# A change to a kernel

A Trainium2 kernel in Tile. Each change is traced through the code before it is run; then its result is given, and at the end why.

## The inputs

From the reference program:

~~~python
D_MODEL = 1024
BATCH = 1
SEQ = 256
DEPTH = 2
DEC_BATCH = 8
DEC_SEQ = 8
PAST_LEN = 2048
PAGE_SIZE = 128
N_MIXERS = 2
N_LAYERS_A = (DEPTH + 1) // 2
N_LAYERS_B = DEPTH // 2
EPS = 1e-6
D_A = 2 * D_MODEL
G_A = 8
DG_A = D_A // G_A
CHUNK_A = 128
H_B = 8
DK_B = D_MODEL // 8
DV_B = 2 * D_MODEL // H_B
D_B = H_B * DV_B
QK_B = 2 * H_B * DK_B
PROJ_B = QK_B + 2 * D_B + 2 * H_B
CONV_B = 4
CHUNK_B = 64
F_BIAS_INIT = 3.0
D_FF = 2816
CONV_F = 3
kernel_name = "hybrid_gmlp_mlstm_convffn_step"
_drawn_inputs = setup_inputs
def setup_inputs(seed: int = 0) -> dict:
    key = jax.random.key(seed)
    ks = jax.random.split(key, 32)
    def nrm(k, shape, scale):
        return jax.random.normal(k, shape, jnp.float32) * scale
    return {
        "x_prompt": nrm(ks[0], (BATCH, SEQ, D_MODEL), 1.0),
        "x_sample": nrm(ks[1], (DEC_BATCH, DEC_SEQ, D_MODEL), 1.0),
        "state_mlstm_C": nrm(ks[2], (N_LAYERS_B, DEC_BATCH, H_B, DK_B, DV_B), 0.1),
        "state_mlstm_n": nrm(ks[3], (N_LAYERS_B, DEC_BATCH, H_B, DK_B), 0.5),
        "state_mlstm_m": nrm(ks[4], (N_LAYERS_B, DEC_BATCH, H_B), 1.0),
        "state_mlstm_conv": nrm(ks[5], (N_LAYERS_B, DEC_BATCH, CONV_B - 1, QK_B), 1.0),
        "state_ffn_conv": nrm(ks[6], (DEPTH, DEC_BATCH, CONV_F - 1, D_FF), 1.0),
        "norm_mix_g": 1.0 + nrm(ks[7], (DEPTH, D_MODEL), 0.02),
        "norm_ffn_g": 1.0 + nrm(ks[8], (DEPTH, D_MODEL), 0.02),
        "final_norm_g": 1.0 + nrm(ks[9], (D_MODEL,), 0.02),
        "a_w_in": nrm(ks[10], (N_LAYERS_A, D_MODEL, 2 * D_A), D_MODEL ** -0.5),
        "a_ln_g": 1.0 + nrm(ks[11], (N_LAYERS_A, D_A), 0.02),
        "a_ln_b": nrm(ks[12], (N_LAYERS_A, D_A), 0.02),
        "a_w_s": nrm(ks[13], (N_LAYERS_A, G_A, CHUNK_A, CHUNK_A), CHUNK_A ** -0.5),
        "a_b_s": 1.0 + nrm(ks[14], (N_LAYERS_A, G_A, CHUNK_A), 0.1),
        "a_w_out": nrm(ks[15], (N_LAYERS_A, D_A, D_MODEL), D_A ** -0.5),
        "b_w_in": nrm(ks[16], (N_LAYERS_B, D_MODEL, PROJ_B), D_MODEL ** -0.5),
        "b_conv_w": nrm(ks[17], (N_LAYERS_B, CONV_B, QK_B), CONV_B ** -0.5),
        "b_conv_b": nrm(ks[18], (N_LAYERS_B, QK_B), 0.02),
        "b_bias_i": nrm(ks[19], (N_LAYERS_B, H_B), 0.1),
        "b_bias_f": F_BIAS_INIT + nrm(ks[20], (N_LAYERS_B, H_B), 0.5),
        "b_gn_g": 1.0 + nrm(ks[21], (N_LAYERS_B, D_B), 0.02),
        "b_w_out": nrm(ks[22], (N_LAYERS_B, D_B, D_MODEL), D_B ** -0.5),
        "f_w_up": nrm(ks[23], (DEPTH, D_MODEL, 2 * D_FF), D_MODEL ** -0.5),
        "f_conv_w": nrm(ks[24], (DEPTH, CONV_F, D_FF), CONV_F ** -0.5),
        "f_conv_b": nrm(ks[25], (DEPTH, D_FF), 0.02),
        "f_w_down": nrm(ks[26], (DEPTH, D_FF, D_MODEL), D_FF ** -0.5),
    }
def setup_inputs(seed=0):
    import zlib
    import numpy as np
    out = dict(_drawn_inputs(seed))
    spreads = {}
    factors = {'final_norm_g': 2.845, 'a_ln_g': 2.909, 'a_ln_b': 2.906, 'b_gn_g': 6.943, 'f_conv_b': 3.72}
    for name, (base, spread) in spreads.items():
        noise = np.random.default_rng([zlib.crc32(name.encode()), seed]).standard_normal(out[name].shape)
        drawn = base * np.exp(spread * noise) if base else spread * noise
        out[name] = __import__('jax').numpy.asarray(drawn.astype(out[name].dtype))
    for name, factor in factors.items():
        out[name] = (out[name] * factor).astype(out[name].dtype)
    return out
~~~

## The kernel

This version passes the check below. Parts that the changes do not touch are left out, as marked.

~~~python
from contextlib import ExitStack, contextmanager
import numpy as np
import concourse.bass as bass
import concourse.bacc as bacc
import concourse.tile as tile
from concourse import mybir
from concourse.bass_isa import ReduceOp
from concourse.bass_utils import run_bass_kernel_spmd
F32 = mybir.dt.float32
F32R = mybir.dt.float32r
AF = mybir.ActivationFunctionType
ALU = mybir.AluOpType
MULT, ADD, SUB, MAX = ALU.mult, ALU.add, ALU.subtract, ALU.max
P = 128
EPS = 1e-6
TP = 256
NB, NS = 8, 8
T = TP + NB * NS
D = 1024
KD = D // P
DA = 2048
KA = DA // P
NH = 8
DK = 128
DV = 256
DFF = 2816
KF = DFF // P
CW = DV + 2
HV = 160
TURNED = range(1, NH - 1)
V_MIX, V_FFN, V_FIN, V_GN, V_LG, V_LB, V_CB, V_FB, V_FW, V_CW = 0, 16, 32, 40, 56, 72, 88, 104, 148, 280
NVEC = V_CW + 64
def halves(t):
    return t.rearrange("p (a b) -> p a b", a=2)
def parity(x):
    return x.rearrange("p (b a) -> p a b", a=2)
def weave(t):
    return t.rearrange("p (a b) -> p b a", a=2)
def weave_v(t):
    return t[:, :, :CW // 2].rearrange("p a b -> p b a")
class Net:
    def __init__(self, nc, tc, I, O):
        self.nc, self.tc, self.I, self.O = nc, tc, I, O
    def pin(self, ins):
        self.tc.keep_in_program_order(ins)
    strict = False
    def behind(self, ins, first):
        self.tc.add_manual_dep(ins.ins, first.ins.name, mybir.DependencyInfo(
            mybir.DependencyClass.NoSync, mybir.DependencyReason.DATA), reason="behind")
    def hold(self, ins):
        if self.strict:
            self.pin(ins)
        return ins
    def mm(self, out, lhsT, rhs, start, stop, skip=False):
        self.pin(self.nc.tensor.matmul(out, lhsT, rhs, start=start, stop=stop, skip_group_check=skip))
    def tr(self, out, in_, ident):
        self.pin(self.nc.tensor.transpose(out, in_, ident))
    def mm3(self, out, ah, al, bh, bl, start, stop):
        self.mm(out, ah, bh, start, False)
        self.mm(out, ah, bl, False, False)
        self.mm(out, al, bh, False, stop)
    def weights(self):
        I = self.I
        q = []
        def add(w, b, *groups, k0=0):
            for kn in groups:
                q.append((w, b, k0, kn))
                k0 += kn
        add(I["a_wv"], 0, 4)
# ... lines 70 to 80 left out
        def ffn(l):
            for b in range(2 * KF):
                add(I["f_up"][l], b, 8)
            for b in range(KD):
                add(I["f_dn"][l], b, 8, 7, 7)
# ... lines 86 to 103 left out
    AHEAD, SPLIT_AHEAD = 4, 1
    low_last = False
    EARLY_OUT = {(4, 5): (0, 1), (5, 3): (2,), (5, 5): (3, 4), (6, 3): (5,), (6, 5): (6, 7)}
    def prefetch(self, n, m):
        nc = self.nc
        while len(self.loaded) < min(n, len(self.wq)):
            w, b, k0, kn = self.wq[len(self.loaded)]
            raw = self.wraw.tile([P, 8, P], F32, tag="raw", name="raw")
# ... lines 112 to 119 left out
        while len(self.halved) < min(m, len(self.wq)):
# ... lines 121 to 123 left out
            wh = self.wsp.tile([P, 8, P], F32R, tag="wh", name="wh")
            wl = self.wsp.tile([P, 8, P], F32R, tag="wl", name="wl")
# ... lines 126 to 142 left out
    def behind_split(self):
        with self.tc.issue_after(self.last_split.ins), self.tc.issue_after(self.last_low.ins):
            yield
    def take(self):
        i = self.used
        self.prefetch(i + 1 + self.AHEAD, i + 1 + self.SPLIT_AHEAD)
        self.used += 1
        wl = self.halved[i]
        self.halved[i] = None
        return wl, self.wq[i][3]
    def chunk(self, ps, rhs, first, last, part=None, mid=None):
        if part is None:
            (wh, wl), kn = self.take()
# ... lines 156 to 168 left out
    def block(self, kt, rhs, ps=None, mid=None):
        if ps is None:
            ps = self.psm.tile([P, 512], F32, tag="pm", name="pm")
        done = 0
        while done < kt:
            kn = self.wq[self.used][3]
            self.chunk(ps, lambda k: rhs(done + k), done == 0, done + kn == kt, mid=mid)
            done += kn
        return ps
# ... lines 178 to 201 left out
    def vec(self, c):
        return self.xv[:, c:c + 1] if c < 16 else self.vecs[:, c:c + 1]
    def norm_block(self, m, gcol):
        nc = self.nc
        x, h, l = self.xT[:, m, :], self.xh[:, m, :], self.xl[:, m, :]
        if gcol != V_MIX:
            x, h, l = parity(x), halves(h), halves(l)
        g = self.vec(gcol + m)
        self.hold(nc.scalar.activation(h, x, AF.Copy, scale=g))
        self.hold(nc.vector.scalar_tensor_tensor(l, x, g, h.bitcast(F32), op0=MULT, op1=SUB))
    def square_block(self, m, keep=False):
        nc = self.nc
        x = self.xT[:, m, :]
        if m == 0:
            self.acc = self.tp.tile([P, T], F32, tag="acc", name="acc", bufs=2)
            nc.scalar.activation(self.acc, x, AF.Square)
        else:
            self.sq = self.tp.tile([P, T], F32, tag="sq", name="sq", bufs=2)
            self.sq_made = nc.scalar.activation(self.sq, x, AF.Square)
            if not keep:
                self.acc_made = nc.vector.tensor_tensor(self.acc, self.acc, self.sq, op=ADD)
    def tokens(self, a, t):
        return a[:, (0, P, T - P)[t]:(P, TP, T)[t]]
    def norm_mean(self):
        nc = self.nc
        B = T // 32
        tr = self.tp.tile([P, T], F32, tag="sq", name="trn", bufs=2)
        u = self.tp.tile([P, B], F32, tag="nu", name="nu", bufs=2)
        w = self.tp.tile([64, B], F32, tag="nw", name="nw", bufs=2)
        self.r = self.tp.tile([P, B + 2], F32, tag="nr", name="nr", bufs=2)
# ... lines 232 to 238 left out
    def norm_cols(self, copy):
        r = self.r
        copy(r[:32, T // 32:], r[:32, T // 32 - 2:T // 32])
        self.rc = self.tp.tile([P, 3], F32, tag="rc", name="rc", bufs=2)
        for q in range(4):
            copy(self.rc[32 * q:32 * q + 32], r[:32, q::4])
    def norm_spread(self):
        nc = self.nc
        B = T // 32
        r = self.r[:, :B]
        nc.vector.tensor_copy(r[32:64], r[:32])
        nc.vector.tensor_copy(r[64:], r[:64])
        rb = self.tp.tile([P, T], F32, tag="rb", name="rb", bufs=1)
        self.rb_made = nc.vector.transpose(rb.rearrange("p (j b) -> p j b", b=32), r.unsqueeze(2).to_broadcast([P, B, 32]))
        self.rb = rb
    def x_rhs(self, k):
        return self.xh[:, k, :], self.xl[:, k, :]
    def residual(self, m, ps):
        x = self.xT[:, m, :]
        self.nc.vector.tensor_tensor(x, ps[:, :T], x, op=ADD)
    def residual_norm(self, m, ps, gcol):
        self.residual(m, ps)
        self.norm_block(m, gcol)
        self.square_block(m)
    def split_y(self, yh, yl, y):
        self.split(halves(yh), halves(yl), parity(y))
    def split(self, yh, yl, y):
        self.parts = (self.nc.scalar.copy(yh, y), self.nc.vector.tensor_tensor(yl, y, yh.bitcast(F32), op=SUB))
    def layer_a(self):
        nc, tc, I, O = self.nc, self.tc, self.I, self.O
        with tc.tile_pool(name="ya", bufs=1) as yp, tc.tile_pool(name="la", bufs=1) as lp:
            yh = yp.tile([P, KA, T], F32R, name="yh_a")
            yl = yp.tile([P, KA, T], F32R, name="yl_a")
            v = lp.tile([P, 2, DA], F32, name="v_a")
            vs = lp.tile([P, NH, P], F32, name="v_s")
            st = lp.tile([P, 2, 4, 6], F32, name="st_a")
            sts = lp.tile([P, 8, 6], F32, name="st_s")
            mv = lp.tile([P, 3, 2], F32, name="mv_a")
            ws = lp.tile([P, NH, P], F32, name="ws_a")
            wss = lp.tile([P, NH, P], F32, name="wss_a")
            bs = lp.tile([P, NH, P], F32, name="bs_a")
            rsum = lp.tile([P, NH, P], F32, name="rs_a")
            trit = lp.tile([P, P], F32, name="trit")
            bdt = lp.tile([P, 64], F32, name="bdt")
            xs = lp.tile([P, KD, P], F32R, name="xs_a")
            def x_in(k):
                c = slice(16 + k * T, 16 + k * T + T)
                self.hold(nc.sync.dma_start(self.xv[:, c], I["xv"][:, 2 * P:][:, c]))
            def x_parts(k):
                self.norm_block(k, V_MIX)
                nc.gpsimd.tensor_copy(xs[:, k, :64], self.xh[:, k, TP:T])
                nc.gpsimd.tensor_copy(xs[:, k, 64:], self.xl[:, k, TP:T])
# ... lines 291 to 315 left out
            def group(q, hooks, k=0):
                if q not in vps:
                    pool, tag = (self.psa, "pa") if q % 2 else (self.psm, "pm")
                    vps[q] = [pool.tile([P, 512], F32, tag=tag, name="pv_a") for _ in range(3)]
                self.natural(vps[q], xs, hooks, k)
            folded = {}
            def v_fold(q):
                ps = vps[q]
                tmp = folded[q] = lp.tile([P, 2, P], F32, tag="vs", name="vs_a", bufs=2)
                s4 = ps[2].rearrange("p (a b f) -> p a b f", a=2, b=2)
                for par, r, o in ((0, slice(64, P), slice(0, 64)), (1, slice(0, 64), slice(64, P))):
                    nc.scalar.copy(tmp[r], s4[o, :, par, :])
                    nc.vector.tensor_tensor(tmp[r], s4[r, :, par, :], tmp[r], op=ADD)
            def v_out(q):
                cs = slice(q * 512, (q + 1) * 512)
                if q not in folded:
                    v_fold(q)
                ps, tmp = vps.pop(q), folded.pop(q)
                vq = vs[:, 2 * q:2 * q + 2, :]
                for t, src, vv, out in ((0, ps[0], v[:, 0, cs], st[:, 0, q, :]), (1, ps[1], v[:, 1, cs], st[:, 1, q, :]),
                                        (2, tmp, vq, sts[:, q, :])):
                    nc.scalar.activation(vv, src, AF.Gelu_apprx_tanh, scale=self.rc[:, t:t + 1])
                    nc.vector.bn_stats(out, vv if t < 2 else vv.rearrange("p a f -> p (a f)"))
            def squares():
                with tc.issue_after(self.last_split.ins):
                    for m in range(KD - 4, KD):
                        self.square_block(m)
            def rows_in(k):
                if k + 4 < KD:
                    x_in(k + 4)
                if k + 1 < KD:
                    x_parts(k + 1)
                if k > 3:
                    with tc.issue_after(self.last_split.ins):
                        self.square_block(k - 4)
# ... lines 351 to 360 left out
            def spread():
                with tc.issue_after(low.ins):
                    self.norm_spread()
# ... lines 364 to 367 left out
            ve = lp.tile([P, 3], F32, name="ve_a")
            rs = lp.tile([P, 3], F32, name="rstd_a")
            def v_stats():
                for r, o in ((slice(64, P), slice(0, 64)), (slice(0, 64), slice(64, P))):
                    nc.scalar.copy(sts[r, 4:, :], sts[o, :4, :])
                for t in range(3):
                    nc.vector.bn_aggr(mv[:, t, :], st[:, t] if t < 2 else sts)
                nc.vector.tensor_scalar(ve, mv[:, :, 1], EPS, None, op0=ADD)
                nc.gpsimd.tensor_tensor(rs, ve, self.mhalf.to_broadcast([P, 3]), op=ALU.pow)
                self.ve_made = nc.vector.scalar_tensor_tensor(ve, mv[:, :, 0], -1.0, rs, op0=MULT, op1=MULT)
            def normalise(q):
                for t in range(3):
                    vv = v[:, t, q * 512:(q + 1) * 512] if t < 2 else vs[:, 2 * q:2 * q + 2, :]
                    nc.scalar.activation(vv, vv, AF.Identity, scale=rs[:, t:t + 1], bias=ve[:, t:t + 1])
            gains = []
            def gains_in(q):
                cs = slice(q * 512, (q + 1) * 512)
                gB = lp.tile([P, 512], F32, tag="gB", name="gB", bufs=2)
                bB = lp.tile([P, 512], F32, tag="bB", name="bB", bufs=2)
                for par, r in enumerate((slice(64, P), slice(0, 64))):
                    self.pin(nc.sync.dma_start(gB[r], I["a_ln_g"][par:par + 1, cs].to_broadcast([64, 512])))
                    self.pin(nc.sync.dma_start(bB[r], I["a_ln_b"][par:par + 1, cs].to_broadcast([64, 512])))
                gains.append((gB, bB))
            def v_rows(q):
                cs = slice(q * 512, (q + 1) * 512)
                gB, bB = gains[q]
                halves = (slice(64, P), slice(0, 64))
                with tc.issue_after(self.acc_made.ins):
                    nc.vector.tensor_tensor(gB, gB, vs[:, 4 * q:4 * q + 4, :].rearrange("p a f -> p (a f)"), op=MULT)
                nc.vector.tensor_tensor(bB, bB, gB, op=ADD)
                for par, r in enumerate(halves):
                    nc.sync.dma_start(O["chunk_v"][par, :, cs], bB[r])
            us, ms = {}, {}
            def mix(b):
                g = b // 2
                pm = self.psa.tile([P, 512], F32, tag="pa", name="pmix")
# ... lines 404 to 410 left out
                b2 = lp.tile([P, 1, P], F32, tag="b2", name="b2", bufs=2)
                with tc.issue_after(self.ve_made.ins):
                    nc.vector.scalar_tensor_tensor(b2, rsum[:, g:g + 1, :], self.vec(V_LB + b), bs[:, g:g + 1, :], op0=MULT, op1=ADD)
                y = self.tp.tile([P, T], F32, tag="yf", name="y_a", bufs=2)
# ... lines 415 to 426 left out
            for b in range(16):
# ... lines 428 to 430 left out
                t = lp.tile([P, T], F32, tag="ur", name="ur", bufs=2)
                nc.vector.tensor_tensor(halves(t), parity(ps[:, :T]), halves(self.rb), op=MULT)
                u = lp.tile([P, T], F32, tag="u", name="u", bufs=6)
# ... lines 434 to 453 left out
    def ffn(self, l, gnext):
        nc, tc, I, O = self.nc, self.tc, self.I, self.O
        NPAD = 2 + TP + 10 * NB
        NC = NPAD - 2
        with tc.tile_pool(name=f"yf{l}", bufs=1) as yp, tc.tile_pool(name=f"lf{l}", bufs=1) as lp:
            yh = yp.tile([P, KF, T], F32R, name=f"yh_f{l}")
            yl = yp.tile([P, KF, T], F32R, name=f"yl_f{l}")
            stt = self.fst[l]
            nst = lp.tile([P, KF, 18], F32, name=f"fns{l}")
            pads = []
            for i in range(3):
                pd = lp.tile([P, NPAD], F32, name=f"fpad{l}_{i}")
# ... lines 466 to 468 left out
            def conv(b, ps):
# ... lines 470 to 477 left out
                cv = lp.tile([P, NC], F32, tag="cv", name="fcv", bufs=3)
# ... lines 479 to 482 left out
                gl = lp.tile([P, T], F32, tag="gl", name="fgl", bufs=4)
# ... lines 484 to 487 left out
            def gate(b, ps):
                gl = gls.pop(b)
                y = self.tp.tile([P, T], F32, tag="yf", name="y_f", bufs=2)
                nc.vector.tensor_tensor(y, ps[:, :T], self.rb, op=MULT)
                nc.vector.tensor_tensor(y, y, gl, op=MULT)
                self.split_y(yh[:, b, :], yl[:, b, :], y)
# ... lines 494 to 517 left out
    def final(self, block, lp):
        nc, O = self.nc, self.O
        xg = lp.tile([P, KD, T], F32, name="xg")
        def gain(m, c=slice(0, T)):
            return nc.scalar.activation(xg[:, m, c], self.xT[:, m, c], AF.Copy, scale=self.vec(V_FIN + m))
# ... lines 523 to 527 left out
        ps = block(last)
        x = self.xT[:, last, :]
        sq = self.tp.tile([P, T], F32, tag="sq", name="sq", bufs=2)
        pcs = [self.psa.tile([P, 512], F32, tag="pa", name="pc") for _ in range(3)]
        ms = self.tp.tile([P, 3], F32, tag="ms", name="msf", bufs=2)
        rc = self.tp.tile([P, 3], F32, tag="rc", name="rcf", bufs=2)
        cols = [slice(0, P), slice(P, TP), slice(TP, T)]
        rows = {}
        def turn(t, m0, m1):
            if t not in rows:
                pool, tag = ((self.psm, "pm"), (self.psa, "pa"))[t]
                rows[t] = [pool.tile([P, 512], F32, tag=tag, name="pt") for _ in range(2)]
            for m in range(m0, m1):
                self.tr(rows[t][m // 4][:, m % 4 * P:(m % 4 + 1) * P], xg[:, m, cols[t]], self.ident)
        def power(a, z):
            nc.gpsimd.tensor_tensor(rc[:, a:z], ms[:, a:z], self.mhalf.to_broadcast([P, z - a]), op=ALU.pow)
# ... lines 544 to 558 left out
        y = lp.tile([P, 2, D], F32, name="y_p")
        def out(t, a, z, make):
            b, o = a // 512, a % 512
            self.pin(make(y[:, t, a:z], rows[t][b][:, o:o + z - a], rc[:, t:t + 1]))
            nc.sync.dma_start(O["y"][:, D * t + a:D * t + z], y[:, t, a:z])
# ... lines 564 to 567 left out
        pb = self.psm.tile([P, 512], F32, tag="pm", name="pb")
        self.mm(pb[:, :64], rc[:, 2:3].to_broadcast([P, P]), self.ident[:, 64:], True, True)
        ys = lp.tile([P, KD, 64], F32, name="y_s")
        self.pin(nc.vector.tensor_tensor(ys, xg[:, :, TP:], pb[:, :64].unsqueeze(1).to_broadcast([P, KD, 64]), op=MULT))
        nc.sync.dma_start(O["y"][:, 2 * D:], ys)
    def layer_b(self):
        nc, tc, I, O = self.nc, self.tc, self.I, self.O
        mm, mm3 = self.mm, self.mm3
        NPAD = 3 + TP + 11 * NB
        NC = NPAD - 3
        KSC = DK ** -0.5
        with ExitStack() as ctx:
            lp = ctx.enter_context(tc.tile_pool(name="lb", bufs=1))
            stt, mk = self.bst, self.mk
            nst = lp.tile([P, 16, 27], F32, name="bns")
            gnh = lp.tile([P, 16], F32, name="gnh")
            colsT = lp.tile([P, 3, 96], F32, name="cols")
            X = lp.tile([P, 392], F32R, name="X")
            sel = lp.tile([P, P], F32R, name="sel")
            mo = lp.tile([8, 9], F32, name="mo")
            pads = []
            for i in range(3):
                pd = lp.tile([P, NPAD], F32, name=f"bpad{i}")
                nc.gpsimd.memset(pd[:, 0:3], 0.0)
                pads.append(pd)
            def seg(x):
                return x.rearrange("p (b s) -> p b s", s=NS)
            def pairs(x):
                return x.rearrange("p (j e) -> p j e", e=16)
            def apart(x):
                return x.rearrange("p (j e) -> p j e", e=32)[:, :, :16]
            def sample(x):
                return x[:, TP:NC].rearrange("p (b e) -> p b e", e=11)[:, :, 3:]
            def sample_q(h):
                q = S[h]["q"][0]
                return sample(q) if h < NH - 1 else seg(q[:, TP:T])
            def twice(x):
                return sample(x).unsqueeze(1).to_broadcast([P, 2, NB, NS])
            def gates(rp):
                bif, rst, selr = self.bif, self.rst, self.selr
                RS = rp.tile([P, 384], F32, name="RS")
# ... lines 609 to 611 left out
                def row(name, n=T):
                    return rp.tile([8, n], F32, name=name)
                b, m, aM, g = [row("g" + str(i)) for i in range(4)]
                zi, az = [rp.tile([40, T], F32, name=n) for n in ("zi", "az")]
# ... lines 616 to 619 left out
                pg = self.psa.tile([P, 512], F32, tag="pa", name="pg")
                pz = self.psa.tile([P, 512], F32, tag="pa", name="pz")
                grh, grl = [rp.tile([P, T], F32R, name=n) for n in ("grh", "grl")]
                def shares():
                    for k in range(0, KD, 4):
                        for j in range(4):
                            mm(pg[32 * j:32 * j + 32, :T], self.wg[:, k + j, :], self.xT[:, k + j, :], k == 0, k > 0, skip=True)
                    self.split(grh, grl, pg[:, :T])
                def add_up():
                    for g_ in (grh, grl):
                        mm(pz[:, :T], self.gsum, g_, g_ is grh, g_ is grl)
# ... lines 631 to 666 left out
                ML = M[:, TP + NS - 1::NS]
# ... lines 668 to 695 left out
                pt = self.psm.tile([P, 512], F32, tag="pm", name="pt")
# ... lines 697 to 702 left out
            S = [dict() for _ in range(NH)]
            Y = {}
            def qk_epi(h, j, ps):
# ... lines 706 to 714 left out
                cv = lp.tile([P, NC], F32, tag="cv", name="bcv", bufs=2)
# ... lines 716 to 719 left out
                th = lp.tile([P, NC], F32, tag="th", name="bth", bufs=2)
                s["th"] = nc.scalar.activation(th, cv, AF.Tanh, scale=0.5)
                qs = lp.tile([P, 384], F32, tag="qs", name="qs", bufs=2)
                n = TP if h == NH - 1 else NC
                s["q_"] = nc.vector.scalar_tensor_tensor(qs[:, :n], th[:, :n], 1.0, cv[:, :n], op0=ADD, op1=MULT),
                if n < NC:
                    s["q_"] += nc.vector.scalar_tensor_tensor(seg(qs[:, TP:T]), sample(th), 1.0, sample(cv), op0=ADD, op1=MULT),
                    if j:
                        nc.scalar.copy(qs[:, T:384], qs[:, TP:T])
                        s["ks2"] = qs[:, TP:384]
                nm = "kh" if j else "qh"
                n = P if j else TP
                hh = lp.tile([P, n], F32R, tag=nm, name=nm, bufs=1)
                ll = lp.tile([P, n], F32R, tag=nm + "l", name=nm + "l", bufs=1)
                if j:
                    self.split(hh, ll, qs[:, :n])
                else:
                    self.split_y(hh, ll, qs[:, :n])
                s["hi"] = self.parts[0]
                if j and h < NH - 1:
                    s["ks2"] = lp.tile([P, P], F32, tag="ks2", name="ks2", bufs=2)
                    nc.scalar.copy(s["ks2"].rearrange("p (i b e) -> p i b e", i=2, e=NS), twice(qs))
                    if h in TURNED:
                        turn(h, 0, s["ks2"][:, :64])
                s["qk"[j]] = (qs, hh, ll)
                return self.parts[1]
            def v_epi(h, j, ps):
                vT = lp.tile([P, 384], F32, tag="vT", name="vTb", bufs=2)
                n = TP if h in TURNED else T
                made = nc.scalar.copy(vT[:, :n], ps[:, :n])
                if n == T:
                    made = nc.scalar.copy(vT[:, T:384], ps[:, TP:T])
                if h == 1 and not j:
                    self.behind(S[h]["th"], made)
                if n < T:
                    turn(h, 1 + j, ps[:, TP:T])
                S[h].setdefault("vT", []).append(vT)
            def turn(h, i, x):
                s = S[h]
                if not i:
                    s["kv"] = lp.tile([P, 2, 3, 32], F32, tag="kv", name="kv", bufs=2)
                    s["nat"] = lp.tile([P, 3, P], F32, tag="nat", name="nat", bufs=2)
                s.setdefault("turns", []).append(nc.vector.transpose(s["kv"][:, :, i, :], x))
                a, z = ((0, 1), None, (1, 3))[i] or (0, 0)
                for c in range(2) if z else ():
                    for q in range(0, P, 32):
                        s.setdefault("gathers", []).append(
                            nc.gpsimd.tensor_copy(s["nat"][32 * c:32 * c + 32, a:z, q:q + 32], s["kv"][q:q + 32, c, a:z, :]))
                if not i:
                    nc.gpsimd.tensor_copy(s["nat"][64:, 0, :], s["nat"][:64, 0, :])
            def rows_in(h):
                mb = hp.tile([P, 392], F32, tag="Mb", name="Mb", bufs=3)
                nc.sync.dma_start(mb, I["rows"][h:h + 1, :].to_broadcast([P, 392]))
                S[h]["rows"] = mb
            def scores(h):
# ... lines 775 to 777 left out
                pb = s["rows"] if h else self.psa.tile([P, 512], F32, tag="pa", name="pMb")
                sc = self.psa.tile([P, 512], F32, tag="pa", name="psc")
                mm3(sc[:, :TP], kh, kl, weave(qh), weave(ql), True, True)
                mm(sc[:, TP:384], k[:, P:TP], q[:, P:TP], True, True)
                mm(sc[:, 384:448], s["ks2"], sample_q(h), True, True)
                if not h:
                    mm(pb[:, :392], sel, X, True, True)
                w = hp.tile([P, 448], F32, tag="w", name="w", bufs=1)
# ... lines 786 to 798 left out
                if not h:
                    dec = hp.tile([P, NB], F32, name="dec")
# ... lines 801 to 803 left out
                Pf = hp.tile([P, 448], F32, tag="Pf", name="Pf", bufs=1)
                Ph = hp.tile([P, 384], F32R, tag="Ph", name="Ph", bufs=1)
                Pl = hp.tile([P, 384], F32R, tag="Pl", name="Pl", bufs=1)
# ... lines 807 to 811 left out
                both = Ps.rearrange("p i (j e) -> p i j e", e=32)[:, :, :, :16]
                s["Ps"] = nc.scalar.copy(both[64:], both[:64]), self.parts[1]
                s["P"] = (Ph, Pl, dec)
            def v_nat(h):
                s = S[h]
                n = 2 if h in TURNED else 3
                pv = [self.psa.tile([P, 512], F32, tag="pa", name="pv") for _ in range(n - 1)]
                dsts = [halves(pv[t // 2][:, (t % 2) * DV:(t % 2 + 1) * DV]) for t in range(n)]
                if n < 3:
                    dsts.append(s["nat"][:, 1:])
                for t in range(n):
                    for e in range(2):
                        self.tr(dsts[t][:, e], s["vT"][e][:, t * P:(t + 1) * P], self.ident)
                for t in range(3):
                    dst = dsts[t]
                    sc = self.rc[:, t:t + 1]
                    a = slice(0, P if t < n else 64)
                    made = nc.scalar.activation(vh[a, t, :, :P], dst[a], AF.Copy, scale=sc[a])
                    if t == n:
                        self.behind(made, s["Ps"][0])
                    r, out = (a, vl[:, t, :, :P]) if t < 2 else (slice(64, P) if t < n else a, vh[64:, t, :, :P])
                    low = nc.vector.scalar_tensor_tensor(out, dst[r], sc[r], vh[r, t, :, :P].bitcast(F32), op0=MULT, op1=SUB)
                    if t == 1:
                        self.v_low = low
                    else:
                        self.v_last = low
                if h == 1:
                    for first in S[0]["yh"]:
                        self.behind(first, made)
                nc.scalar.copy(vb[:, :, :P], vh[:, 2, :, :P])
                self.vb_made = nc.scalar.copy(vb[:32, :, :P], vh[32:64, 2, :, :P])
            def v_first(h):
                return nc.scalar.copy(vh[32:64, 2, :, :P], vh[:32, 2, :, :P])
            def k_nat(h):
                s = S[h]
                ks = s["k"][0]
                pool, tag = (self.psm, "pm") if 0 < h < NH - 1 else (self.psa, "pa")
                pk = pool.tile([P, 512], F32, tag=tag, name="pk")
                for t in range(2 if h in TURNED else 3):
                    self.tr(pk[:, t * P:(t + 1) * P], ks[:, t * P:(t + 1) * P] if t < 2 else s["ks2"], self.ident)
                kgh = hp.tile([P, 2, P], F32R, tag="kgh", name="kgh", bufs=1)
                kgl = hp.tile([P, 2, P], F32R, tag="kgl", name="kgl", bufs=1)
                kgs = hp.tile([P, 2, P], F32R, tag="kgs", name="kgs", bufs=1)
                kgz = hp.tile([P, NB, P], F32R, tag="kgz", name="kgz", bufs=1)
                g = colsT[:, 2, 32 + h:33 + h]
                src = s["nat"][:, 0] if h in TURNED else pk[:, 2 * P:3 * P]
                for i, (r, o) in enumerate(((slice(0, 32), slice(32, 64)), (slice(32, 64), slice(0, 32)))):
                    made = nc.scalar.activation(kgs[:, i, :], src, AF.Copy, scale=g)
                    if h in TURNED:
                        self.behind(made, s["Ps"][0])
                    s["ks"] = nc.vector.scalar_tensor_tensor(kgs[o, i, :], src[r], g[r], kgs[r, i, :].bitcast(F32), op0=MULT, op1=SUB)
                s["kg"] = (kgh, kgl, kgs, kgz)
                if h < NH - 1:
                    k_mask(h)
                def prompt():
                    self.kg_parts = []
                    for t in range(2):
                        g = colsT[:, t, 32 + h:33 + h]
                        src = pk[:, t * P:(t + 1) * P]
                        self.kg_parts.append(nc.scalar.activation(kgh[:, t, :], src, AF.Copy, scale=g))
                        self.kg_parts.append(nc.vector.scalar_tensor_tensor(kgl[:, t, :], src, g, kgh[:, t, :].bitcast(F32), op0=MULT, op1=SUB))
                if h < NH - 1:
                    prompt()
                return prompt
            def k_mask(h):
                _, _, kgs, kgz = S[h]["kg"]
                if h == NH - 1:
                    for b in range(NB):
                        self.behind(nc.scalar.activation(kgz[:, b, :], kgs[:, b // 4, :].bitcast(F32), AF.Copy, scale=mk[:, b:b + 1]), self.dn_made)
                    return
                for i in (0, 4):
                    nc.gpsimd.tensor_tensor(kgz[:, i:i + 4, :], kgs[:, i // 4, :].bitcast(F32).unsqueeze(1).to_broadcast([P, 4, P]),
                                            mk[:, i:i + 4].unsqueeze(2).to_broadcast([P, 4, P]), op=MULT)
            def state_in(h):
                S[h].setdefault("C", [])
                for i in range(4) if h else (len(S[h]["C"]),):
                    C0 = lp.tile([P, 2, CW], F32, tag="C0", name="C0", bufs=8)
                    nc.sync.dma_start(C0, I["C0"][h, :, 2 * i:2 * i + 2, :])
                    S[h]["C"].append(C0)
            def inter(h):
                s = S[h]
                s["num2"] = self.psa.tile([P, 512], F32, tag="pa", name="num")
                for c in range(2):
                    for j in range(4):
                        b = 2 * j + c
                        z = NS + 32 * b - NS * c
                        mm(s["num2"][32 * j:32 * j + 32, :CW], Qz[:, z:z + 32], s["C"][j][:, c, :], c == 0, False, skip=True)
            def numer(h):
                s = S[h]
                Ph, Pl, dec = s["P"]
                num = [self.psa.tile([P, 512], F32, tag="pa", name="num") for _ in range(2)] + [s["num2"]]
# ... lines 903 to 912 left out
            def stats(h, between=None):
# ... lines 914 to 918 left out
                for t in range(3):
                    self.dn_made = nc.scalar.activation(dn[:, t:t + 1], num[t][:, DV:DV + 1], AF.Abs)
                    if h == NH - 1:
                        self.behind(self.dn_made, first)
                bst = hp.tile([P, 3, 6], F32, tag="bstat", name="bstat", bufs=1)
                for t in range(3):
                    made = nc.vector.bn_stats(bst[:, t, :], num[t][:, :DV])
                    if h == NH - 1:
                        self.behind(made, self.kg_parts[3])
                    nc.vector.bn_aggr(mv[:, t, :], bst[:, t:t + 1, :])
                rd = hp.tile([P, 3], F32, tag="rd", name="rd", bufs=1)
                nc.vector.tensor_tensor(rd, dn, colsT[:, :, 64 + h], op=MAX)
                t1 = hp.tile([P, 3], F32, tag="t1", name="t1", bufs=1)
                nc.vector.scalar_tensor_tensor(t1, rd, EPS, rd, op0=MULT, op1=MULT)
                self.t_made = nc.vector.scalar_tensor_tensor(t1, t1, 1e-36, mv[:, :, 1], op0=MAX, op1=ADD)
                sl = hp.tile([P, 3], F32, tag="sl", name="sl", bufs=1)
                raised = nc.gpsimd.tensor_tensor(sl, t1, self.mhalf.to_broadcast([P, 3]), op=ALU.pow)
                if h + 1 in TURNED:
                    self.behind(S[h + 1]["turns"][0], self.t_made)
                    self.behind(S[h + 1]["gathers"][0], raised)
                s["norm"] = num, mv, sl
                if between:
                    between()
                    normed(h)
            def normed(h):
                src, mv, sl = S[h].pop("norm")
                nb = hp.tile([P, 3], F32, tag="nb", name="nb", bufs=1)
                made = nc.vector.scalar_tensor_tensor(nb, mv[:, :, 0], -1.0, sl, op0=MULT, op1=MULT)
                if h == NH - 1:
                    self.pin(made)
                for t in range(3):
                    if h == NH - 1 and t:
                        scaled = nc.vector.tensor_scalar(hn[:, t, :], src[t][:, :DV], mv[:, t, 0:1], sl[:, t:t + 1], op0=SUB, op1=MULT)
                        if t == 2:
                            self.behind(scaled, made)
                    else:
                        nc.scalar.activation(hn[:, t, :], src[t][:, :DV], AF.Identity, scale=sl[:, t:t + 1], bias=nb[:, t:t + 1])
                return made
            def state_prompt(h):
                s = S[h]
                kgh, kgl, _, _ = s["kg"]
                pc = self.psa.tile([P, 512], F32, tag="pa", name="pCp")
                for t in range(2):
                    mm3(pc[:, :CW], kgh[:, t, :], kgl[:, t, :], weave_v(vh[:, t]), weave_v(vl[:, t]), t == 0, t == 1)
                Cp = hp.tile([P, CW], F32, tag="Cp", name="Cp", bufs=1)
                nc.scalar.copy(Cp, pc[:, :CW])
                nc.sync.dma_start(O["Cp"][h], Cp)
            def state_sample(h, i, later=False):
# ... lines 967 to 969 left out
                pcs = [pool.tile([P, 512], F32, tag=tag, name="pcs") for pool, tag in
# ... lines 971 to 974 left out
                def update():
                    for u in range(2):
                        b = 2 * i + u
                        made = nc.vector.scalar_tensor_tensor(C0[:, u, :], C0[:, u, :], dec[:, b:b + 1], pcs[u][:, :CW], op0=MULT, op1=ADD)
                    nc.sync.dma_start(O["Cs"][h, :, 2 * i:2 * i + 2, :], C0)
                    return made
                return update if later else update()
            def o_epi(h, j, ps):
                o = lp.tile([P, T], F32, tag="ob", name="o_b", bufs=1)
                made = nc.vector.tensor_tensor(o, ps[:, :T], self.rb, op=MULT)
                th = lp.tile([P, T], F32, tag="tho", name="th_o", bufs=4)
                nc.scalar.activation(th, o, AF.Tanh, scale=0.5)
                S[h].setdefault("o", []).append(th)
                return made
            def finish(h):
                s = S[h]
                yh = hp.tile([P, 2, T], F32R, tag="yhb", name="yhb", bufs=6)
                yl = hp.tile([P, 2, T], F32R, tag="ylb", name="ylb", bufs=6)
                for e in range(2):
                    pt = self.psa.tile([P, 512], F32, tag="pa", name="phn")
# ... lines 995 to 997 left out
                    y = self.tp.tile([P, T], F32, tag="yf", name="y_b", bufs=2)
# ... lines 999 to 1006 left out
                    s.setdefault("yl", []).append(nc.vector.scalar_tensor_tensor(l2, yp, g, h2.bitcast(F32), op0=MULT, op1=SUB))
                    Y[2 * h + e] = (yh[:, e, :], yl[:, e, :])
            def early(h, r):
                for m in self.EARLY_OUT.get((h, r), ()):
                    self.residual(m, self.block(8, lambda k: Y[k]))
            with tc.tile_pool(name="rows", bufs=1) as rp:
                gates(rp)
            hp = ctx.enter_context(tc.tile_pool(name="hb", bufs=1))
            vh = hp.tile([P, 3, 2, HV], F32R, name="vh")
            vl = hp.tile([P, 2, 2, HV], F32R, name="vl")
            vb = hp.tile([P, 2, HV], F32R, name="vb")
            Qz = hp.tile([P, NS + 32 * NB], F32, name="Qz")
            Ps = hp.tile([P, 2, P], F32R, name="Ps")
            hn = hp.tile([P, 3, DV], F32, name="hn")
# ... lines 1021 to 1028 left out
            for i in range(2):
                dns.append(hp.tile([P, 3], F32, name=f"dn{i}"))
                mvs.append(hp.tile([P, 3, 2], F32, name=f"mv{i}"))
            def blk():
                return self.block(KD, self.x_rhs)
            part, done = {}, {}
            def begin(m):
                new = m not in part
                if new:
                    part[m], done[m] = self.psm.tile([P, 512], F32, tag="pm", name="pm"), 8
                n = self.wq[self.used][3]
                self.chunk(part[m], lambda k: Y[done[m] + k], new, False)
                done[m] += n
            for h in range(NH):
# ... lines 1043 to 1045 left out
                if h:
                    ps = S[h].pop("ps") if h == 1 else blk()
                    if h == 2:
                        self.behind(self.last_low, S[1]["Pl"])
                        for low in (*S[0]["yl"], S[1]["ks"]):
                            self.behind(low, self.last_low)
                    qk_epi(h, 0, ps)
                    early(h, 0)
                    ps = blk()
                    if h == 1:
                        self.behind(self.last_split, S[0]["hi"])
                    qk_epi(h, 1, ps)
                    if h == 1:
# ... lines 1059 to 1134 left out
            def between():
                with tc.issue_after(self.t_made.ins):
                    self.prefetch(0, self.used + 2)
                self.behind(self.last_split, self.vb_made)
                o_epi(h, 0, ps)
# ... lines 1140 to 1142 left out
            o_epi(h, 1, self.block(KD, self.x_rhs, self.psa.tile([P, 512], F32, tag="pa", name="pm")))
# ... lines 1144 to 1160 left out
    def run(self):
        nc, tc, I, O = self.nc, self.tc, self.I, self.O
        with tc.tile_pool(name="const", bufs=1) as cp, tc.tile_pool(name="xp", bufs=1) as xp, \
                tc.tile_pool(name="wraw", bufs=4) as wraw, tc.tile_pool(name="wsp", bufs=3) as wsp, \
                tc.tile_pool(name="tp", bufs=2) as tp, \
                tc.tile_pool(name="psm", bufs=3, space=bass.MemoryType.PSUM) as psm, \
                tc.tile_pool(name="psa", bufs=5, space=bass.MemoryType.PSUM) as psa:
            self.wraw, self.wsp, self.tp, self.psm, self.psa = wraw, wsp, tp, psm, psa
            xw = xp.tile([P, 2 * P + 16 + KD * T], F32, name="xT")
            self.w0, self.xv = xw[:, :2 * P].rearrange("p (k e) -> p k e", e=P), xw[:, 2 * P:]
            self.xT = self.xv[:, 16:].rearrange("p (k t) -> p k t", k=KD)
            self.xh = xp.tile([P, KD, T], F32R, name="xh")
            self.xl = xp.tile([P, KD, T], F32R, name="xl")
            self.vecs = cp.tile([P, NVEC], F32, name="vecs")
            self.ident = cp.tile([P, P], F32, name="ident")
            self.ones = cp.tile([P, P], F32, name="ones")
            self.mhalf = cp.tile([P, 1], F32, name="mhalf")
            self.fst = [cp.tile([P, KF, 16], F32, name=f"fst{l}") for l in range(2)]
            self.bst = cp.tile([P, 16, 24], F32, name="bst")
            self.bif = cp.tile([40, 1 + NB], F32, name="bif")
            self.rst = cp.tile([40, 2, T], F32, name="rst")
            self.selr = cp.tile([P, P], F32, name="selr")
            self.mk = cp.tile([P, NB], F32, name="mk")
            self.gate = cp.tile([P, 2 * P], F32, name="gate")
            self.wg = cp.tile([P, KD, 32], F32, name="wg")
            self.gsum = cp.tile([P, P], F32R, name="gsum")
# ... lines 1187 to 1191 left out
            warm = cp.tile([P, 1], F32, name="warm")
            nc.scalar.activation(warm, self.mhalf, AF.Gelu_apprx_tanh)
            nc.vector.memset(self.ones, 1.0)
            self.onesr = cp.tile([P, P], F32R, name="onesr")
            nc.gpsimd.memset(self.onesr.bitcast(F32), 1.0)
            pw = psa.tile([P, 512], F32, tag="pa", name="pw")
# ... lines 1198 to 1211 left out
def _blocks(w, order=None):
    K, N = w.shape
    b = w.reshape(K // P, P, N // P, P).transpose(2, 1, 0, 3)
    return np.ascontiguousarray(b if order is None else b[order])
def _cols(v):
    return v.reshape(-1, P).T
def _lay_out(i):
# ... lines 1219 to 1231 left out
    a["a_wss"] = np.ascontiguousarray(np.tile(ws[:, :NS, :NS].transpose(2, 0, 1), (NB, 1, NB)))
# ... lines 1233 to 1257 left out
    C = i["state_mlstm_C"][0]
# ... lines 1259 to 1282 left out
_OUTS = dict(y=(P, KD * T), chunk_v=(2, 64, NH * P), f_state=(2, P, KF, 18), b_state=(P, 16, 27), Cp=(NH, P, CW),
             Cs=(NH, P, NB, CW), m=(8, 9))
def kernel(**inputs):
    arrays = _lay_out({k: np.asarray(v) for k, v in inputs.items()})
    nc = bacc.Bacc("TRN2", target_bir_lowering=False, num_devices=1)
    I = {k: nc.dram_tensor("in_" + k, v.shape, F32, kind="ExternalInput").ap() for k, v in arrays.items()}
    I["rows"] = nc.dram_tensor("rows", (NH, 392), F32).ap()
    O = {k: nc.dram_tensor("out_" + k, s, F32, kind="ExternalOutput").ap() for k, s in _OUTS.items()}
# ... lines 1291 to 1306 left out
~~~

## The check

Each version is built for the chip and then run in the instruction-level simulator with its race detector on. The run must end, and the outputs must be finite and agree with the reference within bounds. A version can fail by a data race, a semaphore race, a deadlock, NaN or inf, wrong values, a read of memory that it has not written, or a refusal by the build. The simulator fills memory that was never written with NaN and refuses most reads of bytes that still belong to an earlier tile. Tile gives a tile its slot at its first write; tiles of one tag take their slots in the order in which the code first writes them, while other ready work may be reordered; a deadlock over slots is found when the kernel is built.

## Change 1, to the kernel above

~~~diff
--- before.py
+++ after.py
@@ -27,7 +27,7 @@
 KF = DFF // P
 CW = DV + 2
 HV = 160
-TURNED = range(1, NH - 1)
+TURNED = range(2, NH - 1)
 V_MIX, V_FFN, V_FIN, V_GN, V_LG, V_LB, V_CB, V_FB, V_FW, V_CW = 0, 16, 32, 40, 56, 72, 88, 104, 148, 280
 NVEC = V_CW + 64
 def halves(t):
@@ -47,6 +47,9 @@
     def behind(self, ins, first):
         self.tc.add_manual_dep(ins.ins, first.ins.name, mybir.DependencyInfo(
             mybir.DependencyClass.NoSync, mybir.DependencyReason.DATA), reason="behind")
+    def in_order(self, *row):
+        for first, ins in zip(row, row[1:]):
+            self.behind(ins, first)
     def hold(self, ins):
         if self.strict:
             self.pin(ins)
@@ -739,34 +742,28 @@
                 if j and h < NH - 1:
                     s["ks2"] = lp.tile([P, P], F32, tag="ks2", name="ks2", bufs=2)
                     nc.scalar.copy(s["ks2"].rearrange("p (i b e) -> p i b e", i=2, e=NS), twice(qs))
-                    if h in TURNED:
-                        turn(h, 0, s["ks2"][:, :64])
                 s["qk"[j]] = (qs, hh, ll)
                 return self.parts[1]
             def v_epi(h, j, ps):
                 vT = lp.tile([P, 384], F32, tag="vT", name="vTb", bufs=2)
-                n = TP if h in TURNED else T
-                made = nc.scalar.copy(vT[:, :n], ps[:, :n])
-                if n == T:
+                made = nc.scalar.copy(vT[:, :T], ps[:, :T])
+                if h not in TURNED:
                     made = nc.scalar.copy(vT[:, T:384], ps[:, TP:T])
                 if h == 1 and not j:
                     self.behind(S[h]["th"], made)
-                if n < T:
-                    turn(h, 1 + j, ps[:, TP:T])
                 S[h].setdefault("vT", []).append(vT)
-            def turn(h, i, x):
+                if h in TURNED and j:
+                    turn(h)
+            def turn(h):
                 s = S[h]
-                if not i:
-                    s["kv"] = lp.tile([P, 2, 3, 32], F32, tag="kv", name="kv", bufs=2)
-                    s["nat"] = lp.tile([P, 3, P], F32, tag="nat", name="nat", bufs=2)
-                s.setdefault("turns", []).append(nc.vector.transpose(s["kv"][:, :, i, :], x))
-                a, z = ((0, 1), None, (1, 3))[i] or (0, 0)
-                for c in range(2) if z else ():
+                kv = lp.tile([P, 2, 3, 32], F32, tag="kv", name="kv", bufs=1)
+                s["nat"] = lp.tile([P, 3, P], F32, tag="nat", name="nat", bufs=1)
+                s["turns"] = [nc.vector.transpose(kv[:, :, i, :], x)
+                              for i, x in enumerate((s["ks2"][:, :64], s["vT"][0][:, TP:T], s["vT"][1][:, TP:T]))]
+                for c in range(2):
                     for q in range(0, P, 32):
-                        s.setdefault("gathers", []).append(
-                            nc.gpsimd.tensor_copy(s["nat"][32 * c:32 * c + 32, a:z, q:q + 32], s["kv"][q:q + 32, c, a:z, :]))
-                if not i:
-                    nc.gpsimd.tensor_copy(s["nat"][64:, 0, :], s["nat"][:64, 0, :])
+                        nc.gpsimd.tensor_copy(s["nat"][32 * c:32 * c + 32, :, q:q + 32], kv[q:q + 32, c])
+                nc.gpsimd.tensor_copy(s["nat"][64:, 0, :], s["nat"][:64, 0, :])
             def rows_in(h):
                 mb = hp.tile([P, 392], F32, tag="Mb", name="Mb", bufs=3)
                 nc.sync.dma_start(mb, I["rows"][h:h + 1, :].to_broadcast([P, 392]))
@@ -827,10 +824,10 @@
                     sc = self.rc[:, t:t + 1]
                     a = slice(0, P if t < n else 64)
                     made = nc.scalar.activation(vh[a, t, :, :P], dst[a], AF.Copy, scale=sc[a])
-                    if t == n:
-                        self.behind(made, s["Ps"][0])
+                    s.setdefault("hi_parts", []).append(made)
                     r, out = (a, vl[:, t, :, :P]) if t < 2 else (slice(64, P) if t < n else a, vh[64:, t, :, :P])
                     low = nc.vector.scalar_tensor_tensor(out, dst[r], sc[r], vh[r, t, :, :P].bitcast(F32), op0=MULT, op1=SUB)
+                    s.setdefault("lo_parts", []).append(low)
                     if t == 1:
                         self.v_low = low
                     else:
@@ -838,7 +835,12 @@
                 if h == 1:
                     for first in S[0]["yh"]:
                         self.behind(first, made)
-                nc.scalar.copy(vb[:, :, :P], vh[:, 2, :, :P])
+                vb_first = nc.scalar.copy(vb[:, :, :P], vh[:, 2, :, :P])
+                if h in TURNED:
+                    y, hi, k = S[h - 1]["yh"], s["hi_parts"], s["kg_parts"]
+                    self.in_order(y[0], s["ks_hi"][0], y[1], hi[0], hi[1], s["ks_hi"][1], hi[2], k[0], k[2], vb_first)
+                    y, lo = S[h - 1]["yl"], s["lo_parts"]
+                    self.in_order(y[0], y[1], s["ks_lo"][0], lo[0], s["ks_lo"][1], lo[2], lo[1], k[1], k[3])
                 self.vb_made = nc.scalar.copy(vb[:32, :, :P], vh[32:64, 2, :, :P])
             def v_first(h):
                 return nc.scalar.copy(vh[32:64, 2, :, :P], vh[:32, 2, :, :P])
@@ -857,9 +859,9 @@
                 src = s["nat"][:, 0] if h in TURNED else pk[:, 2 * P:3 * P]
                 for i, (r, o) in enumerate(((slice(0, 32), slice(32, 64)), (slice(32, 64), slice(0, 32)))):
                     made = nc.scalar.activation(kgs[:, i, :], src, AF.Copy, scale=g)
-                    if h in TURNED:
-                        self.behind(made, s["Ps"][0])
+                    s.setdefault("ks_hi", []).append(made)
                     s["ks"] = nc.vector.scalar_tensor_tensor(kgs[o, i, :], src[r], g[r], kgs[r, i, :].bitcast(F32), op0=MULT, op1=SUB)
+                    s.setdefault("ks_lo", []).append(s["ks"])
                 s["kg"] = (kgh, kgl, kgs, kgz)
                 if h < NH - 1:
                     k_mask(h)
@@ -872,6 +874,7 @@
                         self.kg_parts.append(nc.vector.scalar_tensor_tensor(kgl[:, t, :], src, g, kgh[:, t, :].bitcast(F32), op0=MULT, op1=SUB))
                 if h < NH - 1:
                     prompt()
+                    s["kg_parts"] = self.kg_parts
                 return prompt
             def k_mask(h):
                 _, _, kgs, kgz = S[h]["kg"]
@@ -932,10 +935,7 @@
                 nc.vector.scalar_tensor_tensor(t1, rd, EPS, rd, op0=MULT, op1=MULT)
                 self.t_made = nc.vector.scalar_tensor_tensor(t1, t1, 1e-36, mv[:, :, 1], op0=MAX, op1=ADD)
                 sl = hp.tile([P, 3], F32, tag="sl", name="sl", bufs=1)
-                raised = nc.gpsimd.tensor_tensor(sl, t1, self.mhalf.to_broadcast([P, 3]), op=ALU.pow)
-                if h + 1 in TURNED:
-                    self.behind(S[h + 1]["turns"][0], self.t_made)
-                    self.behind(S[h + 1]["gathers"][0], raised)
+                nc.gpsimd.tensor_tensor(sl, t1, self.mhalf.to_broadcast([P, 3]), op=ALU.pow)
                 s["norm"] = num, mv, sl
                 if between:
                     between()
@@ -944,6 +944,8 @@
                 src, mv, sl = S[h].pop("norm")
                 nb = hp.tile([P, 3], F32, tag="nb", name="nb", bufs=1)
                 made = nc.vector.scalar_tensor_tensor(nb, mv[:, :, 0], -1.0, sl, op0=MULT, op1=MULT)
+                for x in S[h + 1]["turns"] if h + 1 in TURNED else ():
+                    self.behind(x, made)
                 if h == NH - 1:
                     self.pin(made)
                 for t in range(3):
@@ -1045,6 +1047,8 @@
                     rows_in(h)
                 if h:
                     ps = S[h].pop("ps") if h == 1 else blk()
+                    if h - 1 in TURNED:
+                        self.behind(S[h - 1]["kg_parts"][2], self.last_split)
                     if h == 2:
                         self.behind(self.last_low, S[1]["Pl"])
                         for low in (*S[0]["yl"], S[1]["ks"]):
~~~

### Trace

**1. The diff, hunk by hunk.**
- `TURNED` loses head 1 and becomes heads 2 to 6.
- `in_order` chains `behind` edges.
- `qk_epi` no longer calls `turn`.
- `v_epi` always copies `ps[:, :T]`. It copies `T:384` only outside TURNED, and calls `turn(h)` at j=1.
- `turn` is rewritten: tags `kv` and `nat` go from two slots to one, with three transposes, eight gathers and one duplicate.
- `v_nat` and `k_nat` lose their edges to `Ps`, record instructions, and gain two chains.
- `stats` loses its edges on `turns` and `gathers`; `normed` puts all three turns behind `nb`.
- The loop puts `kg_parts[2]` of head h-1 behind `last_split`, for h = 3 to 7.

**2. Shapes in `turn`.** `kv` is [128, 2, 3, 32]. Each transpose takes [128, 64] and writes `kv[:, :, i, :]`, which is [128, 2, 32], as before. Its inputs are now all SBUF. A gather for c=1, q=96 reads `kv[96:128, 1]` as [32, 3, 32] and writes `nat[32:64, :, 96:128]`, the same shape. All starts are multiples of 32. GpSimd sees SBUF only, so the rule in the Trainium skill, PSUM page, is kept. The source of the values has moved from PSUM to `vT`, which holds a plain fp32 copy.

**3. Who writes the bytes that `turn` reads?** `s["vT"][0][:, 256:320]` and `s["vT"][1][:, 256:320]` come from `nc.scalar.copy(vT[:, :T], ps[:, :T])`, T being 320. `append(vT)` stands before `if h in TURNED and j: turn(h)`, so index 1 exists. `s["ks2"][:, :64]` is written in `qk_epi(h, 1)`. The old `v_epi` used `s["kv"]`, which that call made, so the order held already. All inputs are written.

**4. Is an unwritten part of `nat` read?** Gathers with c=0 and 1 fill rows 0 to 63 of all three columns. The last copy fills rows 64 to 127 of column 0. `k_nat` reads `nat[:, 0]` over 128 rows, which are filled. `v_nat` at t=2 has n=2, hence `a = slice(0, 64)`, and the low part also takes `r = a`. Rows 64 to 127 of columns 1 and 2 stay unread. The columns of `vT` past 320 are unread too: t runs over 0 and 1 there, up to column 256.

**5. Head 1 off the turned path.** Both copies run, so `vT` is full to 384. In `v_nat`, n=3, giving `pv` two banks. Three PE transposes per half cover columns 0 to 384, and `dst[64:]` is the duplicated half. In `k_nat`, `pk` takes 3 × 128 fp32 = 1536 bytes of its 2048-byte bank, and `src` is `pk[:, 256:384]`, written by the third transpose. The scale column `self.rc[:, 2]` covers all 128 rows: `norm_cols` fills each 32-row quarter with three columns. Head 0 has this same form, with `pk` in another pool.

**6. Do the extra banks at head 1 block?** Tag `pa` has five slots. `S[0]["yh"]` is used in `v_nat(1)`, so `finish(0)` stands earlier and the readers of head 0's numerators precede it. Two `pv` banks leave three. `pk` was already in `psm` for head 1. No cycle follows from the printed lines.

**7. One slot for `kv` and `nat`.** Head 3 needs head 2's slots. `nat(2)` is last read in `k_nat(2)` and `v_nat(2)`. Could turn(3) be coded before those? The loop reads `S[h - 1]["kg_parts"]` right after the first block of head h, so `k_nat(2)` is coded before head 3's `v_epi`. The position of `v_nat(2)` lies in unprinted loop lines; its `hi_parts[2]` waits for head 1's outputs and `ks_hi[1]`, nothing of head 3. Tile supplies the slot waits. Space shrinks.

**8. Turns behind `nb`.** `normed(h-1)` needs `turns` of head h at trace time; the old `stats(h-1)` indexed the same list, so it exists. Does `nb` depend on the turns? It comes from `mv` and `sl` of head h-1, through `numer(h-1)`, `bn_stats` and `pow`. The turns feed only `kv(h)` and `nat(h)`, read by head h's splits. Those follow head h-1's normalisation. No cycle. At h=7, `h + 1 in TURNED` is false before `S[8]` is evaluated.

**9. The ACT chain.** It runs yh0, ks_hi0, yh1, hi0, hi1, ks_hi1, hi2, k0, k2, vb_first. The DVE chain runs yl0, yl1, ks_lo0, lo0, ks_lo1, lo2, lo1, k1, k3. Crossings include: ks_lo0 needs ks_hi0; lo0 needs hi0; ks_lo1 needs ks_hi1; lo2 needs hi2; lo1 needs hi1; k1 needs k0; k3 needs k2. Each of these points from ACT to DVE. Could a DVE member hold back an ACT member? `ks_hi1` writes `kgs[:, 1]`, while `ks_lo0` writes `kgs[32:64, 0]`; `vb_first` needs `lo2`, and lo2 needs nothing from k0 or k2. The chains are acyclic. `kg_parts` alternates ACT and DVE, so indices 0, 2 and 1, 3 match their engines.

**10. Does yh1 behind ks_hi0 close a loop through PE?** ks_hi0(4) needs `nat(4)` and the single `kgs` slot of head 3. yh1(3) feeds the early output block at (4, 5). A loop would need `nat(4)` or the release of head 3's `kgs` slot to wait for PE work placed after that block. `state_sample` and the loop are partly left out; the printed lines show no such order.

**11. `kg_parts[2]` behind `last_split`.** For head h, `take` has split one chunk ahead. With three `wsp` slots the split of chunk i+1 needs chunk i-2's matmuls done. k2(h-1) feeds `state_prompt(h-1)`. Does that stand on PE before chunk i-2? The calls are unprinted, but `normed(h-1)` refers to turns of head h, so that work likely lies in head h's round. The existing head-2 edge from `S[1]["ks"]` to `last_low` has this form as well. At (4, 5), chunk i-2 is an early block needing yh1(3), which stands before k2(4) in the chain. No loop shows.

**12. Removed edges.** All were `NoSync` edges for placement. Data waits on `Ps`, `sl` and `nat` come from Tile's own access tracking, so none is lost. `vh[:, 2]` and `vb` keep their read-after-write waits.

**13. Weighing.** No unwritten read, illegal operand or lost wait was found. The riskiest new access is `turn` reading `vT` columns 256 to 320 into single-slot `kv` and `nat`; `nc.scalar.copy(vT[:, :T], ps[:, :T])` and the slot release close it. What remains is a possible cycle between the new placement edges and unprinted PE order. The forecast is a pass.

Verdict before the run: it passes the check (chance of passing: 77 in 100).

### Result

The version passed the check.

## Why change 1 passed

A near version deadlocked:

~~~text
DeadlockException: Deadlock detected!
Tile Mb_6075 (needed by I-6076, InstDMACopy from kernel.py::769) is waiting for a slot of tag 'Mb' (without tag= or offset=, a tile's tag is its name) of pool 'hb' (bufs=3); all of that tag's slots are held by Mb_4998, Mb_5383, Mb_5659.
Tile wh_5664 (needed by I-5666, InstTensorCopy from kernel.py::141) is waiting for a slot of tag 'wh' (without tag= or offset=, a tile's tag is its name) of pool 'wsp' (bufs=3); all of that tag's slots are held by wh_5437, wh_5510, wh_5578.
[cut]
~~~

From that version to this one:

~~~diff
--- before.py
+++ after.py
@@ -28,5 +28,5 @@
 CW = DV + 2
 HV = 160
-TURNED = range(1, NH - 1)
+TURNED = range(2, NH - 1)
 V_MIX, V_FFN, V_FIN, V_GN, V_LG, V_LB, V_CB, V_FB, V_FW, V_CW = 0, 16, 32, 40, 56, 72, 88, 104, 148, 280
 NVEC = V_CW + 64
~~~

The place most likely to break was the new ACT chain in `v_nat`, where it meets an older block that stays in the code. `if h == 1:` runs `for first in S[0]["yh"]: self.behind(first, made)`. There `made` is the last high part, `hi_parts[2]`, so both head-0 `yh` copies are placed after it. The new chain begins `self.in_order(y[0], s["ks_hi"][0], y[1], hi[0], hi[1], s["ks_hi"][1], hi[2], ...)` with `y = S[h - 1]["yh"]`. At h=1 that places the same copies before `hi[2]`.

Both orders together form a cycle. `TURNED = range(2, NH - 1)` keeps it out: `if h in TURNED` is false at h=1, and for heads 2 to 6 the older block does not run.

The near version differs only in `range(1, NH - 1)`, which applies both orders at head 1, and the build reported a deadlock. Its message names waits for tags `Mb` and `wh`, with three slots of each held. The part shown does not name the pair of copies. The stuck slots are likely downstream of this cycle. A second contributor is not excluded: `self.behind(low, self.last_low)` also acts on `S[0]["yl"]` and `S[1]["ks"]`, members of the DVE chain at head 1. The deciding rule comes from the code: placement edges must not form a cycle.

On a chip. No chip run of this version is shown, and a pass in the simulator leaves that open.

The trace in hindsight. The forecast was right. No single step decided it: steps 8 to 11 looked for cycles and found none. Step 9, "The chains are acyclic", holds for the printed lines at heads 2 to 6, but the trace never quoted `for first in S[0]["yh"]: self.behind(first, made)`. Step 5 took head 1 "off the turned path" and checked only shapes and banks, so the line that mattered most went unweighed. Step 6 used `S[0]["yh"]` only to place `finish(0)` in code order. One inference, in step 8, is false: "the old `stats(h-1)` indexed the same list, so it exists". The old list got its first entry in `qk_epi(h, 1)`, while the new list is made only in `v_epi(h, 1)`, so the old use does not show that the new list exists when `normed(h-1)` is traced. The call order lies in loop lines left out, and the pass shows that the list does exist by then. Steps 7, 10 and 11 rested on loop lines left out, step 11 partly on a guess about where `state_prompt` stands. The result settles their doubts about a build deadlock over `kv`, `nat`, PE order and `last_split`.

To carry over. When a change adds a chain of placement edges over recorded instructions, list every older manual edge on those same instructions, with its direction, for each loop index the guard admits, the first index above all.
